# A change to a kernel

A Trainium2 kernel in raw Bass. Each change is traced through the code before it is run; then its result is given, and at the end why.

## The inputs

From the reference program:

~~~python
D_MODEL = 2048
BATCH = 1
SEQ = 256
DEPTH = 1
MIX_WIDTH = D_MODEL
ATTN_WIDTH = MIX_WIDTH // 2
LRU_WIDTH = MIX_WIDTH - ATTN_WIDTH
HEAD_DIM = 64
N_Q_HEADS = ATTN_WIDTH // HEAD_DIM
N_KV_HEADS = 4
Q_PER_KV = N_Q_HEADS // N_KV_HEADS
WINDOW = 128
BLOCK = 128
ROPE_THETA = 10000.0
LRU_BLOCK = 64
N_LRU_BLOCKS = LRU_WIDTH // LRU_BLOCK
CONV_WIDTH = 4
CONV_PAD_LEFT = 2
CONV_PAD_RIGHT = CONV_WIDTH - 1 - CONV_PAD_LEFT
LRU_C = 8.0
PEER_HEADS = 8
PEER_QDIM = 256
PEER_HALF = PEER_QDIM // 2
N_KEYS = 128
N_EXPERTS = N_KEYS * N_KEYS
PEER_TOPK = 16
PEER_CHUNK = 128
EPS = 1e-6
NEG = -1e30
Q_COLS = N_Q_HEADS * HEAD_DIM
KV_COLS = N_KV_HEADS * HEAD_DIM
IN_COLS = Q_COLS + 2 * KV_COLS + 2 * LRU_WIDTH
DEPTH_2 = 2
N_A_LAYERS = DEPTH_2 // 2
N_B_LAYERS = DEPTH_2 - N_A_LAYERS
SSD_EXPAND = 2
SSD_D_INNER = SSD_EXPAND * D_MODEL
SSD_HEAD_DIM = 64
SSD_N_HEADS = SSD_D_INNER // SSD_HEAD_DIM
SSD_N_GROUPS = 8
SSD_HEADS_PER_GROUP = SSD_N_HEADS // SSD_N_GROUPS
def setup_inputs(seed=0):
    out = dict(first_inputs(seed))
    for name, value in second_inputs(seed + 1).items():
        if name != "x":
            out[name + "_2"] = value
    return out
def setup_inputs(seed=0):
    import zlib
    import numpy as np
    out = dict(_drawn_inputs(seed))
    spreads = {}
    factors = {'sink': 8.0,
     'fwd_ba': 8.0,
     'fwd_bx': 8.0,
     'bwd_ba': 8.0,
     'bwd_bx': 8.0,
     'g_attn_out': 4.927,
     'g_lru_out': 5.356,
     'g_ffn': 8.0,
     'ada_b_2': 6.647,
     'ln_g_2': 3.938,
     'ln_b_2': 4.016,
     'a_conv_b_2': 8.0,
     'a_D_2': 8.0,
     'a_norm_g_2': 8.0}
    for name, (base, spread) in spreads.items():
        noise = np.random.default_rng([zlib.crc32(name.encode()), seed]).standard_normal(out[name].shape)
        drawn = base * np.exp(spread * noise) if base else spread * noise
        out[name] = __import__('jax').numpy.asarray(drawn.astype(out[name].dtype))
    for name, factor in factors.items():
        out[name] = (out[name] * factor).astype(out[name].dtype)
    return out
~~~

## The kernel

This version passes the check below. Parts that the changes do not touch are left out, as marked.

~~~python
from contextlib import ExitStack
import numpy as np
import concourse.bass as bass
from concourse import mybir
ALU = mybir.AluOpType
ACT = mybir.ActivationFunctionType
AX = mybir.AxisListType
F32 = mybir.dt.float32
F32R = mybir.dt.float32r
BF16 = mybir.dt.bfloat16
U32 = mybir.dt.uint32
ds = bass.ds
P = 128
S = 256
TT = S // P
D = 2048
KC = D // P
TILE = 1024
# ... lines 19 to 30 left out
EB = NK // QUARTERS
ADA = 512
# ... lines 33 to 70 left out
FIRST_BODY = {}
BODIES = 0
for _name, _n in STREAM:
    FIRST_BODY[_name] = BODIES
# ... lines 75 to 90 left out
        self.eng, self.sem, self.n = eng, sem, 0
# ... lines 92 to 111 left out
def build(nc, a, out):
    ctx = ExitStack()
    with ctx:
# ... lines 115 to 119 left out
        def sem(name):
            if name not in names:
                names[name] = ctx.enter_context(nc.semaphore(name))
            return names[name]
        PS = psum("PS", [P, 8, 512])
        X = sb("X", [P, TT, D])
# ... lines 126 to 151 left out
        stat = sb("stat", [P, 16])
# ... lines 153 to 234 left out
        xbc = sb("xbc", [P, BC, S], F32, ssd)
# ... lines 236 to 278 left out
        ada_k = sb("ada_k", [P, 3, ADA], F32, segments)
        ada_acc_k = sb("ada_acc_k", [P, 3, ADA], F32, segments)
# ... lines 281 to 295 left out
        hi_done, lo_done, tile_used = sem("hi_done"), sem("lo_done"), sem("tile_used")
# ... lines 297 to 301 left out
        ACT_BLOCKS = {"gate": 0, "w_pq": 8, "up0": 24, "up1": 56, "up2": 88, "up3": 120, "z": 152, "k2": 184, "q2": 208}
# ... lines 303 to 342 left out
        def tile_source(name, j, u, half=0):
# ... lines 344 to 349 left out
        def _(sp):
            sp.dma_start(X[:, 0, :], a["x"][:, 0, :]).then_inc(x_loaded[0], 16)
            sp.dma_start(pc[:, :], a["pc"]).then_inc(params_loaded, 16)
            sp.dma_start(X[:, 1, :], a["x"][:, 1, :]).then_inc(x_loaded[1], 16)
# ... lines 354 to 384 left out
            for n, (tt, columns) in enumerate(((0, slice(0, TILE)), (0, slice(TILE, D)), (1, slice(0, TILE)),
                                               (1, slice(TILE, TILE + 512)), (1, slice(TILE + 512, D)))):
                sp.wait_ge(sem("out_ready"), n + 1)
                sp.dma_start(out[:, tt, columns], X[:, tt, columns]).then_inc(sem("stored"), 16)
            sp.wait_ge(sem("stored"), 80)
        @block.gpsimd
        def _(pool):
# ... lines 392 to 400 left out
            def low(body, u):
                pool.wait_ge(hi_done, 4 * body + u + 1)
                pool.tensor_tensor(w_lo[:, u, :], raw[:, u, :], w_hi[:, u, :].bitcast(F32), ALU.subtract)\
                    .then_inc(lo_done, 1)
# ... lines 405 to 418 left out
            def ada_tile(stage, segment, k, q, slot, buffer):
                pool.wait_ge(sem(f"ada_used{slot}"), k + (ADA_LOADS[stage, slot] + 1))
                pool.dma_start(buffer[:, slot, :], a["ada_w"][3 * k + (48 * segment + q)])\
                    .then_inc(sem(f"ada_loaded{slot}"), 16)
# ... lines 423 to 425 left out
            for quarter in range(1, QUARTERS):
# ... lines 427 to 429 left out
                down = f"down{quarter - 1 if quarter < 3 else 3}"
# ... lines 431 to 433 left out
            pool.dma_start(row[:, :], a["rows"][0].partition_broadcast(P)).then_inc(sem("rows_loaded"), 16)
# ... lines 435 to 461 left out
            for r in range(2):
                pool.dma_start(a_rows[:, r, :], a["rows"][1 + r].partition_broadcast(P)).then_inc(sem("rows_loaded"), 16)
            pool.dma_start(cd[:, :], a["cd"]).then_inc(sem("distances_loaded"), 16)
            with pool.Fori(0, 16) as k:
                ada_tiles("kv2", k, ada_k)
# ... lines 467 to 473 left out
        def _(pe):
# ... lines 475 to 507 left out
            def channel_blocks(name, free, before):
                with pe.Fori(0, NB[name]) as j:
                    for b in range(2):
                        pe.wait_ge(free, 2 * j + before + b + 1)
# ... lines 512 to 528 left out
            def turned_pair(name, rows):
                n = TURNS[name]
                def turn_chunk(c):
                    if c % 4 == 0:
                        pe.wait_ge(sem("rows_scaled"), 4 * n + c // 4 - 3)
                        pe.wait_ge(sem("rows_scaled_too"), 4 * n + c // 4 - 3)
                    if c >= 6:
                        pe.wait_ge(xt_lo_done, KC * n + c - 5)
                    for tt in range(TT):
                        last = pe.transpose(turned_at(name, c)[:, tt * P:tt * P + P], rows[:, tt, c * P:c * P + P], ident)
                    last.then_inc(xt_turned, 1)
                def chunk_products(c):
# ... lines 541 to 545 left out
                    for b in range(2):
                        u = 2 * b + h
                        last = wide_pair(PAIR_BANKS[name][b], w_hi[:, u, w], w_lo[:, u, w], c)
                        if b == 0 and c % 8 == 7:
# ... lines 550 to 561 stand in the diff
                start = 2
                for end, work in between:
                    if end > start:
                        with pe.Fori(start, end) as j:
                            for b in range(2):
                                pe.wait_ge(free, 2 * j + before + b + 1)
# ... lines 568 to 570 left out
                with pe.Fori(start, NB[name]) as j:
                    for b in range(2):
                        pe.wait_ge(free, 2 * j + before + b + 1)
# ... lines 574 to 599 left out
            def first_turn():
                for c in range(KC):
                    if c >= 8:
                        pe.wait_ge(xt_lo_done, c - 7)
                    for tt in range(TT):
                        last = pe.matmul(PS[:, c % 8, tt * P:tt * P + P], X[:, tt, c * P:c * P + P], diag[:, tt, :],
# ... lines 606 to 706 left out
            def recurrent_sum():
                pe.wait_ge(sem("y_low"), LC)
                pe.wait_ge(sem("lru_squared"), 1)
# ... lines 710 to 722 stand in the diff
                                  skip_group_check=True)
                        pe.matmul(o, y_lo[:, m, t_], w_hi[:, t % 4, c], start=False, stop=False,
                                  skip_group_check=True)
                        last = pe.matmul(o, y_hi[:, m, t_], w_lo[:, t % 4, c], start=False, stop=m == 15,
                                         skip_group_check=True)
                return last
# ... lines 729 to 738 left out
            for t in range(30):
                if t == 16:
                    pe.wait_ge(sem("lru_root"), 1)
                out_tile(t).then_inc(tile_used, 1)
                if t == 4:
# ... lines 744 to 751 stand in the diff
            turned_pair("w_pq", x_rows)
            pe.wait_ge(act_free, 2 + ACT_BLOCKS["w_pq"])
# ... lines 754 to 801 left out
            def up_stage(quarter, n_before):
# ... lines 803 to 813 left out
                if quarter > 1:
                    pe.wait_ge(sem("peer_added"), 2 * quarter - 2)
# ... lines 816 to 828 stand in the diff
                                  skip_group_check=True)
                        pe.matmul(o, st(st_lo, st2_lo, u)[:, t], w_hi[:, u, c], start=False, stop=False,
                                  skip_group_check=True)
                        last = pe.matmul(o, st(st_hi, st2_hi, u)[:, t], w_lo[:, u, c], start=False, stop=stop,
                                         skip_group_check=True)
                return last
            def down_stage(quarter, n_before, spreading, sums):
                down = f"down{quarter}"
# ... lines 837 to 839 left out
                def body(j, half, **at_end):
                    for u in range(4):
# ... lines 842 to 844 left out
                        down_tile(down, j, u, half).then_inc(tile_used, 1)
                def first_body(half):
                    for u in range(4):
                        last_block = None
                        if half == 0 and u == 0 and quarter < 3:
                            last_block = 2 + ACT_BLOCKS[f"up{quarter + 1}"] + EB
                        down_tile(down, 8 * half, u, half, start=u == 0, last_block=last_block).then_inc(tile_used, 1)
# ... lines 852 to 862 left out
                for u in range(4):
                    if spreading and u < 2:
                        spread_parts(14 + u, n_before, u, 4 + 2 * u)
                    down_tile(down, 7, u, 0, stop=u == 3).then_inc(tile_used, 1)
# ... lines 867 to 875 left out
                for u in range(4 if quarter < 3 else 2):
                    if spreading and u % 2 == 0:
                        spread_parts(30 + u // 2, n_before, u // 2, u)
                    down_tile(down, 15, u, 1, stop=u == 3).then_inc(tile_used, 1)
# ... lines 880 to 887 stand in the diff
            down_stage(1, 0, False, 2)
# ... lines 889 to 895 stand in the diff
                step_product()
# ... lines 897 to 934 left out
            def y_pair(b):
# ... lines 936 to 942 left out
                for rows, k, m in heads:
                    pe.matmul(PS[rows, 5 + b % 2, 0:S], xd[:, g % 2, 0, k:k + 64], ex[:, m, 0:S], start=True, stop=False,
                              skip_group_check=True)
                for rows, k, m in heads:
                    pe.matmul(PS[rows, 5 + b % 2, P:S], xd[:, g % 2, 1, k:k + 64], ex[:, m, S:S + P],
# ... lines 948 to 1015 left out
            norm_tile(63, (0,)).then_inc(sem("first_rows"), 1)
# ... lines 1017 to 1020 left out
            wide_blocks("k2", sem("halves_added"), WIDE["k2"])
            ada_sum("a_out", 3, ada_acc_a)
            pe.wait_ge(sem("halves_added"), 2 + WIDE["k2"] + 24)
# ... lines 1024 to 1047 left out
            def head_scores(h, groups):
# ... lines 1049 to 1054 left out
                pe.wait_ge(act_free, 2 + ACT_BLOCKS["q2"] + 3 * h + groups[-1] + 1)
# ... lines 1056 to 1101 left out
            def out_tile(i, rows=range(TT)):
                part, pair = OUT_TILES[i]
                pe.wait_ge(lo_done, 4 * FIRST_BODY["b_out"] + i + 1)
                pe.wait_ge(sem("o_low"), 2 * pair + 2)
                for k in range(2):
                    chunk = 2 * pair + k
                    for tt in rows:
                        o, t, c = PS[:, 2 * part + tt, :], slice(tt * P, tt * P + P), slice(k * 512, k * 512 + 512)
                        pe.matmul(o, o_hi[:, chunk, t], w_hi[:, i % 4, c], start=chunk == 0, stop=False,
                                  skip_group_check=True)
                        pe.matmul(o, o_lo[:, chunk, t], w_hi[:, i % 4, c], start=False, stop=False,
                                  skip_group_check=True)
                        last = pe.matmul(o, o_hi[:, chunk, t], w_lo[:, i % 4, c], start=False, stop=chunk == DH - 1,
                                         skip_group_check=True)
                return last
            pe.wait_ge(act_free, 2 + ACT_BLOCKS["q2"] + 24)
            for i in range(14):
                if i == 3:
                    pe.wait_ge(sem("dist_added"), DH)
                out_tile(i).then_inc(tile_used, 1)
# ... lines 1122 to 1127 left out
            out_tile(14, (0,))
            out_tile(15, (0,)).then_inc(sem("first_rows"), 1)
            out_tile(14, (1,)).then_inc(tile_used, 1)
            out_tile(15, (1,)).then_inc(tile_used, 1)
        @block.scalar
        def _(act):
            def high(body, u, first=False):
                act.wait_ge(raw_loaded[u], 16 * (body + 1))
                if not first:
                    act.wait_ge(tile_used, 4 * body + u - 3)
                act.activation(w_hi[:, u, :], raw[:, u, :], ACT.Copy).then_inc(hi_done, 1)
            def half_out(name, i, b, bank=None):
                act.wait_ge(sem("halves_added"), i + (WIDE[name] + 1))
# ... lines 1141 to 1150 stand in the diff
                        if u % 2 == 1:
                            act.wait_ge(tile_used, 4 * (j + FIRST_BODY[name]) + u + 1)
                            half_out(name, 2 * j + u // 2, u // 2).then_inc(sem("half_out"), 1)
                            act.sem_inc(act_free, 1)
                        high(j + FIRST_BODY[name] + 1, u)
            def bodies(name, evac=None, start=0, n=None, last=False):
                n = NB[name] if n is None else n
                with act.Fori(start, start + n) as j:
                    for u in range(4):
                        if not last:
                            high(j + FIRST_BODY[name] + 1, u)
# ... lines 1162 to 1164 left out
            def first_turned(ahead):
                for c in range(KC):
                    ahead(c)
# ... lines 1168 to 1170 left out
            def scaled_rows(name, rows, c):
                for piece in ROWS_AT.get(c, ()):
                    columns = slice(piece * 512, piece * 512 + 512)
                    act.activation(rows[:, 0, columns], X[:, 0, columns], ACT.Copy, scale=stat[:, 12:13])\
                        .then_inc(sem("rows_scaled"), 1)
            def high_ahead(name, c):
                if c == 14:
                    high(FIRST_BODY[name] + 1, 0)
            def balanced(name, scale, bias, ahead):
                n = TURNS[name]
                for c in range(KC):
                    ahead(c)
# ... lines 1183 to 1192 left out
            def first_root():
                act.activation(stat[:, 10:11], stat[:, 11:12], ACT.Sqrt)
# ... lines 1195 to 1197 left out
            for tt in range(TT):
                act.wait_ge(x_loaded[tt], 16)
                act.activation(PS[:, 0:4, :].rearrange("p b n -> p (b n)"), X[:, tt, :], ACT.Square,
                               accum_out=stat[:, tt:tt + 1]).then_inc(sem("x_squared"), 1)
                act.wait_ge(sem("x_squared"), tt + 1)
            act.wait_ge(params_loaded, 16)
            root(stat[:, 2:4], stat[:, 0:2], 1.0 / D, "eps").then_inc(sem("rms_root"), 1)
            def first_high(c):
                if c % 4 == 2:
                    high(0, c // 4, first=True)
# ... lines 1208 to 1269 left out
            def probs(n):
# ... lines 1271 to 1274 left out
                for i in range(4):
                    last = act.activation(pr[:, i, :], sc[:, i, :], ACT.Exp, bias=sm[:, n, 0, i:i + 1],
                                          accum_out=sm[:, n, 2, i:i + 1])
# ... lines 1278 to 1284 left out
            def row_squares(tt):
                act.wait_ge(sem("attn_out"), 4 * tt + 4)
                act.activation(y_scrap, yn[:, tt, :], ACT.Square, accum_out=stat[:, tt:tt + 1])\
# ... lines 1288 to 1311 left out
            root(stat[:, 2:4], stat[:, 0:2], 1.0 / QC, "eps").then_inc(sem("rms_root"), 1)
# ... lines 1313 to 1323 left out
            def half_squares(tt, half, before=0):
                act.wait_ge(sem("x_half"), before + 2 * half + tt + 1)
# ... lines 1326 to 1331 stand in the diff
                    act.wait_ge(sem("y_mixed"), 1)
                    act.activation(rr[:, 1, :, :], convT[:, :, :], ACT.Square).then_inc(sem("lru_squared"), 1)
# ... lines 1334 to 1338 left out
                if t in (20, 21):
# ... lines 1340 to 1352 stand in the diff
                               scale=pc[:, PC["g_ffn"] + c:PC["g_ffn"] + c + 1]).then_inc(xt_hi_done, 1)
# ... lines 1354 to 1357 left out
            for tt in range(TT):
                for u in (2 * tt, 2 * tt + 1):
                    high(FIRST_BODY["up0"] + 1, u)
# ... lines 1361 to 1379 left out
            def up_stage(quarter):
# ... lines 1381 to 1384 left out
                if quarter > 1:
                    act.wait_ge(stage_lo_done, CHUNKS[f"down{quarter - 2}"] + 2 * EB)
                with act.Fori(0, 15) as j:
                    for u in range(4):
                        high(j + (f + 1), u)
                        if u % 2 == 1:
                            gelu(2 * j + u // 2, u // 2, j + f)
                high(f + 16, 0)
                high(f + 16, 1)
# ... lines 1394 to 1397 left out
                high(f + 16, 2)
                high(f + 16, 3)
                gelu(31, 1, f + 15)
            def down_stage(quarter, more=False):
                f = FIRST_BODY[f"down{quarter}"]
                def body(j, first_chunk):
                    for u in range(4):
                        high(j + (f + 1), u)
# ... lines 1406 to 1408 left out
                body(7, 0)
# ... lines 1410 to 1416 stand in the diff
                for u in range(4 if quarter < 3 else 2):
                    high(f + 16, u)
# ... lines 1419 to 1425 left out
            down_stage(1)
# ... lines 1427 to 1443 stand in the diff
            def silu(i, b):
# ... lines 1445 to 1447 left out
            def convolved_body(j, ahead=None, banks=(0, 1)):
                for u in range(4):
                    if u % 2 == 1:
                        act.wait_ge(tile_used, 4 * j + (4 * FIRST_BODY["xbc"] + u + 1))
                        half_out("xbc", 2 * j + u // 2, u // 2, banks[u // 2]).then_inc(sem("half_out"), 1)
                    if banks == (0, 1) or u:
                        high(j + (FIRST_BODY["xbc"] + 1), u)
                    if ahead and u == 3:
                        ahead()
# ... lines 1457 to 1475 left out
            act.activation(stat[0:SHEADS, 12:13], pc[0:SHEADS, PC["a_log"]:PC["a_log"] + 1], ACT.Exp)\
# ... lines 1477 to 1495 left out
            def squares(g, chunks, gated):
                act.wait_ge(sem("y_gated"), gated)
                return act.activation(sq[:, chunks, :], xbc[:, 4 * g + chunks.start:4 * g + chunks.stop, :], ACT.Square)
# ... lines 1499 to 1542 left out
            root(stat[:, 6:8], a_moments[:, :, 1], 1.0, "ln_eps").then_inc(sem("ln_root"), 1)
# ... lines 1544 to 1583 left out
            def head_exp(h):
                act.wait_ge(sem("head_max"), h + 1)
                act.activation(sc2[:, 0:384], sc2[:, 0:384], ACT.Exp, bias=sm2[:, h % 2, 2:3],
                               accum_out=sm2[:, h % 2, 4:5])
                act.activation(sc2[:, 384:1152], sc2[:, 384:1152], ACT.Exp, bias=sm2[:, h % 2, 3:4],
                               accum_out=sm2[:, h % 2, 5:6]).then_inc(sem("head_exp"), 1)
# ... lines 1590 to 1621 left out
            root(stat[:, 6:8], moments[:, :, 1], 1.0, "ln_eps").then_inc(sem("ln_root"), 1)
        @block.vector
        def _(dve):
            link = Chain(dve, dve_link)
            def low(body, u):
                dve.wait_ge(hi_done, 4 * body + u + 1)
                dve.tensor_tensor(w_lo[:, u, :], raw[:, u, :], w_hi[:, u, :].bitcast(F32), ALU.subtract)\
                    .then_inc(lo_done, 1)
# ... lines 1630 to 1680 left out
            def row_scales(n):
                dve.wait_ge(sem("rms_root"), n + 2)
                dve.reciprocal(stat[:, 12:14], stat[:, 2:4]).then_inc(sem("rstd_done"), 1)
# ... lines 1684 to 1717 left out
            dve.memset(stat[:, 11:12], 1.0).then_inc(sem("root_operand"), 1)
# ... lines 1719 to 1791 left out
            def maxima(n):
# ... lines 1793 to 1803 left out
                link(dve.tensor_reduce(sm[:, n, 0, :], sc[:, :, :], AX.X, ALU.max))
# ... lines 1805 to 1842 left out
                dve.tensor_tensor(y_lo[:, LC + c, :], convT[:, c, :], y_hi[:, LC + c, :].bitcast(F32), ALU.subtract)\
                    .then_inc(sem("y_low"), 1)
# ... lines 1845 to 1850 stand in the diff
                low(f + t // 4, t % 4)
                if t == 4:
# ... lines 1853 to 1859 left out
                if t in (17, 18):
                    if t == 17:
                        dve.wait_ge(tile_used, 4 * FIRST_BODY["w_out"] + 16)
# ... lines 1863 to 1888 stand in the diff
            bodies("w_pq", queries, 1, NB["w_pq"] - 1)
# ... lines 1890 to 1935 left out
            for h in range(2):
# ... lines 1937 to 1939 left out
                link(dve.tensor_reduce(slots[:, h, :, :], match, AX.X, ALU.add))
            dve.wait_ge(sem("pick_exp"), 1)
            link(dve.tensor_reduce(rsum[:, :], pick[:, :, :], AX.X, ALU.add))
# ... lines 1943 to 1953 left out
            for slot in range(3):
                dve.sem_inc(sem(f"ada_used{slot}"), 1)
# ... lines 1956 to 1973 left out
            def apply_parts(n, n_before, quarter, b, bank):
# ... lines 1975 to 1978 left out
                dve.tensor_reduce(gate_sum[:, b, :, :], parts, AX.X, ALU.add).then_inc(sem("gates_summed"), 1)
                dve.wait_ge(sem("gates_summed"), n + (n_before + 1))
                dve.tensor_tensor(x, x, gate_sum[:, b, :, :], ALU.mult).then_inc(sem("gates_applied"), 1)
            def ada_product(stage, k, slot, buffer, acc):
                n = ADA_LOADS[stage, slot]
                dve.wait_ge(sem(f"ada_loaded{slot}"), 16 * k + 16 * (n + 1))
                dve.wait_ge(sem(f"ada_used{slot}"), k + (n + 1))
                dve.scalar_tensor_tensor(acc[:, slot, :], buffer[:, slot, :], silu_c[:, ds(k, 1)], acc[:, slot, :],
                                         ALU.mult, ALU.add).then_inc(sem(f"ada_used{slot}"), 1)
# ... lines 1988 to 1991 left out
            def up_stage(quarter, n_before, next_spread=None):
                f = FIRST_BODY[f"up{quarter}"]
                down = f"down{quarter - 1}"
                link(dve.memset(acc_up[:, :, :], 0.0))
                def body(j):
                    for u in range(4):
                        low(j + (f + 1), u)
# ... lines 1999 to 2001 left out
                        else:
                            ada_product(f"up{quarter}", j, u // 2, ada, acc_up)
# ... lines 2004 to 2010 left out
                low(f + 16, 0)
                for b in range(2):
                    apply_parts(30 + b, n_before, quarter - 1, b, 2 + 2 * b)
                low(f + 16, 1)
# ... lines 2015 to 2017 left out
                for slot in range(2):
                    ada_product(f"up{quarter}", 15, slot, ada, acc_up)
# ... lines 2020 to 2022 left out
                low(f + 16, 2)
                low(f + 16, 3)
            def stage_hid(quarter, chunk, seq, u):
                dve.wait_ge(stage_hi_done, seq + (CHUNKS[f"down{quarter}"] + 1))
                dve.tensor_tensor(st(st_lo, st2_lo, u), one(hid[quarter % 2], chunk), st(st_hi, st2_hi, u).bitcast(F32),
                                  ALU.subtract).then_inc(stage_lo_done, 1)
            def add_half(quarter, half):
                dve.wait_ge(tile_used, 4 * (FIRST_BODY[f"down{quarter}"] + 8 * half + 8))
                if quarter:
                    dve.wait_ge(sem("peer_added"), 2 * quarter - 1 + half)
# ... lines 2033 to 2039 stand in the diff
                    x = X[:, tt, half * TILE:half * TILE + TILE]
                    last = dve.tensor_tensor(x, x, banks(4 * half + 2 * tt, 2), ALU.add)
                last.then_inc(sem("peer_added"), 1)
            def down_stage(quarter, n_before=0, spreading=False, sums=None, products=True, next_spread=None, more=False):
                f = FIRST_BODY[f"down{quarter}"]
                if products:
                    link(dve.memset(acc_down[:, :, :], 0.0))
                def body(j, first_chunk, half, last_spread=False):
                    for u in range(4):
                        low(j + (f + 1), u)
# ... lines 2050 to 2057 left out
                        if products and u:
                            ada_product(f"down{quarter}", j, u - 1, ada, acc_down)
# ... lines 2060 to 2074 left out
                if spreading:
                    low(f + 16, 0)
# ... lines 2077 to 2079 left out
                for u in range(4 if quarter < 3 else 2):
                    if not (spreading and u == 0):
                        low(f + 16, u)
                    if more:
                        stage_hid(quarter + 1, u, u, u)
                    if products and u:
                        ada_product(f"down{quarter}", 15, u - 1, ada, acc_down)
                    if next_spread and u in (1, 2):
                        key_rows(u - 1, *next_spread, u - 1)
# ... lines 2089 to 2101 stand in the diff
            dve.wait_ge(lo_done, 4 * (FIRST_BODY["up0"] + POOL_BODIES + 1))
            with dve.Fori(POOL_BODIES, NB["up0"]) as j:
                for u in range(4):
                    low(j + (FIRST_BODY["up0"] + 1), u)
# ... lines 2106 to 2109 left out
            down_stage(1, sums=2, next_spread=(2 * EB, 2 * EB))
            up_stage(3, 2 * EB, next_spread=(3 * EB, 3 * EB))
# ... lines 2112 to 2119 stand in the diff
            row_scales(2)
            dve.wait_ge(sem("gain_done"), 1)
            def last_down_work(c):
                scaled_rows("xbc", X, c)
                if c == 5:
                    low(FIRST_BODY["xbc"], 3)
                if c in (10, 12):
                    ada_product("down3", 15, c // 2 - 4, ada, acc_down)
# ... lines 2128 to 2136 left out
                    dve.wait_ge(tile_used, 4 * j + (4 * FIRST_BODY["xbc"] + 2 * b + 2))
# ... lines 2138 to 2142 left out
            def rows_scaled(tt):
# ... lines 2144 to 2147 left out
                dve.tensor_tensor(X[:, tt, :], X[:, tt, :], row[:, :], ALU.mult).then_inc(sem("x3_done"), 1)
# ... lines 2149 to 2161 left out
            link(dve.tensor_scalar(stat[hp, 13:14], stat[hp, 12:13], -1.0, None, ALU.mult))
            convolved_body(3)
            link(dve.tensor_scalar(dtp[:, 0, :], dts[:, 0, :], stat[hp, 13:14], None, ALU.mult))
# ... lines 2165 to 2247 left out
            for n in range(SHEADS):
# ... lines 2249 to 2260 left out
                low(FIRST_BODY["z"] + n // 4 + 1, n % 4)
                if n % 4 and n < 62:
                    ada_product("z", n // 4, n % 4 - 1, ada_z, ada_acc_z)
# ... lines 2264 to 2280 left out
            ada_product("z", 15, 1, ada_z, ada_acc_z)
            ada_product("z", 15, 2, ada_z, ada_acc_z)
# ... lines 2283 to 2288 left out
            A_PARTS = ((0, 1024, 0, 2), (1024, 512, 4, 1), (1536, 512, 6, 1))
            def part_product(part, tt):
# ... lines 2291 to 2297 stand in the diff
            def part_added(part, tt):
                first, n, bank, step = A_PARTS[part]
                x = X[:, tt, first:first + n]
                link(dve.scalar_tensor_tensor(x, x, ALPHA, a_product[:, tt, 0:n], ALU.mult, ALU.add))
            def part_moments(part, tt):
                first, n, bank, step = A_PARTS[part]
                for c in range(first // 512, (first + n) // 512):
                    link.post(dve.bn_stats(a_bn[:, tt, c, :], X[:, tt, c * 512:c * 512 + 512]))
# ... lines 2306 to 2312 left out
            for i in range(4 * NB["a_out"]):
# ... lines 2314 to 2317 left out
                if i < 62:
                    low(f + 1 + i // 4, i % 4)
# ... lines 2320 to 2327 left out
                for _ in range(products_at[i]):
                    ada_product("a_out", products // 3, products % 3, ada_a, ada_acc_a)
# ... lines 2330 to 2341 left out
            link(dve.reciprocal(stat[:, 8:10], stat[:, 6:8]))
            dve.scalar_tensor_tensor(stat[:, 2:4], a_moments[:, :, 0], -1.0, stat[:, 8:10], ALU.mult, ALU.mult)\
                .then_inc(sem("ln_scale"), 1)
            def normed_rows(c):
                for piece in ROWS_AT.get(c, ()):
                    columns = slice(piece * 512, piece * 512 + 512)
                    dve.tensor_scalar(X[:, 1, columns], X[:, 1, columns], stat[:, 9:10], stat[:, 3:4], ALU.mult, ALU.add)\
# ... lines 2349 to 2359 stand in the diff
                dve.wait_ge(sem("rows_scaled_too"), 12)
                link(dve.tensor_tensor(X[:, tt, :], X[:, tt, :], a_rows[:, 0, :], ALU.mult))
                last = dve.tensor_tensor(X[:, tt, :], X[:, tt, :], a_rows[:, 1, :], ALU.add)
# ... lines 2363 to 2366 left out
            def product_bodies(name, start, end, first_k):
                with dve.Fori(start, end) as j:
                    if name in WIDE:
                        link.loop_from(j, start, 2)
                    for u in range(4):
                        low(j + FIRST_BODY[name] + 1, u)
                        if u % 2 == 1 and name in WIDE:
                            halves_added(name, one(k2T, 2 * j + u // 2), 2 * j + u // 2, u // 2)
                        if u:
                            ada_product("kv2", j + first_k, u - 1, ada_k, ada_acc_k)
# ... lines 2377 to 2387 stand in the diff
            rows_applied(1)
            product_bodies("k2", 6, 12, 0)
# ... lines 2390 to 2403 left out
            for t in range(16, 48):
                low(f + t // 4, t % 4)
# ... lines 2406 to 2417 left out
            def head_maxima(h):
# ... lines 2419 to 2437 left out
                link.post(dve.tensor_reduce(sm2[:, r, 0:1], sc2[:, 0:384], AX.X, ALU.max))
                link(dve.tensor_reduce(sm2[:, r, 1:2], sc2[:, 384:1152], AX.X, ALU.max))
# ... lines 2440 to 2457 left out
            for i in range(24):
# ... lines 2459 to 2465 left out
                low(f + i // 2, 2 * (i % 2))
                low(f + i // 2, 2 * (i % 2) + 1)
            f = FIRST_BODY["b_out"]
            def part_products(part, rows=range(TT)):
                c = slice(part * 512, part * 512 + 512)
                if part == 0:
# ... lines 2472 to 2478 stand in the diff
            def part_sums(part, rows=range(TT)):
                c = slice(part * 512, part * 512 + 512)
                link.wait()
                for tt in rows:
                    link.post(dve.scalar_tensor_tensor(X[:, tt, c], X[:, tt, c], ALPHA, last_product[:, tt, :],
                                                       ALU.mult, ALU.add))
            def part_stats(part, rows=range(TT)):
                c = slice(part * 512, part * 512 + 512)
                link.wait()
                for tt in rows:
                    link.post(dve.bn_stats(bn[:, tt, part, :], X[:, tt, c]))
# ... lines 2490 to 2492 left out
            for i in range(12):
                low(f + 1 + i // 4, i % 4)
# ... lines 2495 to 2515 left out
            link(dve.tensor_scalar(stat[:, 2:4], moments[:, :, 0], -1.0, None, ALU.mult))
            dve.wait_ge(sem("rows_loaded"), 80)
            def centred(tt, half):
                c = slice(half * TILE, half * TILE + TILE)
                link.post(dve.scalar_tensor_tensor(X[:, tt, c], X[:, tt, c], stat[:, 2 + tt:3 + tt], last_rows[:, 0, c],
                                                   ALU.add, ALU.mult))
            def finished(tt, c):
                dve.scalar_tensor_tensor(X[:, tt, c], X[:, tt, c], stat[:, 8 + tt:9 + tt], last_rows[:, 1, c],
# ... lines 2524 to 2527 left out
            link(dve.reciprocal(stat[:, 8:10], stat[:, 6:8]))
            finished(0, slice(0, TILE))
            finished(0, slice(TILE, D))
# ... lines 2531 to 2533 left out
            finished(1, slice(0, TILE))
            finished(1, slice(TILE, TILE + 512))
# ... lines 2536 to 2614 left out
    half = HD // 2
# ... lines 2616 to 2648 left out
~~~

## The check

Each version is built for the chip and then run in the instruction-level simulator with its race detector on. The run must end, and the outputs must be finite and agree with the reference within bounds. A version can fail by a data race, a semaphore race, a deadlock, NaN or inf, wrong values, a read of memory that it has not written, or a refusal by the build. The simulator fills memory that was never written with NaN and refuses most reads of bytes that still belong to an earlier tile. The race detector takes semaphore waits and drains, with what follows from them, as order. Queue order serves between TensorE's matmuls and transposes, except in the row-tile case below; on another engine it does not order a compute instruction's write after an earlier compute instruction's read, whatever the distance. It also counts as data races, when nothing orders them, two engines on one PSUM bank and 32-partition quadrant, reads included; two matmuls from different row tiles of one tiling mode into one bank and quadrant; and two Pool instructions in which different Q7 cores both read or both write the same 16 partitions, the cores being counted from each operand's start partition. A wait on an engine's compute instruction covers its earlier compute instructions. Most reads of SBUF or PSUM bytes last written under another tensor's name are refused, padding included.

## Change 1, to the kernel above

~~~diff
--- before.py
+++ after.py
@@ -550,12 +550,13 @@
                             last.then_inc(tile_used, 1)
                     if c == KC - 1:
                         last.then_inc(tile_used, 2)
-                for c in range(6):
+                for c in range(4):
                     turn_chunk(c)
                 for c in range(KC):
                     chunk_products(c)
-                    if c + 6 < KC:
-                        turn_chunk(c + 6)
+                    for ahead in ((4, 5) if c == 0 else (c + 5,)):
+                        if ahead < KC:
+                            turn_chunk(ahead)
             def wide_blocks(name, free, before, between=()):
                 for b in range(2):
                     wide_block(name, 1, b)
@@ -710,13 +711,13 @@
                 for c in range(LC):
                     last = pe.matmul(PS[:, 7, 0:S], ones, rr[:, 1, c, :], start=c == 0, stop=c == LC - 1)
                 last.then_inc(sem("lru_summed"), 1)
-            def out_tile(t, rows=range(TT)):
+            def out_tile(t, rows=range(TT), groups=range(2)):
                 half, m = t // 16, t % 16
                 pe.wait_ge(lo_done, 4 * FIRST_BODY["w_out"] + t + 1)
                 if half == 0:
                     pe.wait_ge(sem("y_low"), m + 1)
                 for tt in rows:
-                    for g in range(2):
+                    for g in groups:
                         o = PS[:, 4 * half + 2 * tt + g, :]
                         t_, c = slice(tt * P, tt * P + P), slice(g * 512, g * 512 + 512)
                         pe.matmul(o, y_hi[:, m, t_], w_hi[:, t % 4, c], start=m == 0, stop=False,
@@ -744,8 +745,10 @@
                     recurrent_sum()
             out_tile(30, (0,))
             out_tile(31, (0,)).then_inc(sem("first_rows"), 1)
-            out_tile(30, (1,)).then_inc(tile_used, 1)
-            out_tile(31, (1,)).then_inc(tile_used, 1)
+            out_tile(30, (1,), (0,))
+            out_tile(31, (1,), (0,)).then_inc(sem("first_rows"), 1)
+            out_tile(30, (1,), (1,)).then_inc(tile_used, 1)
+            out_tile(31, (1,), (1,)).then_inc(tile_used, 1)
             pe.wait_ge(sem("x_half"), 3)
             spare_products(28, 4)
             pe.wait_ge(sem("x1_done"), 1)
@@ -816,13 +819,13 @@
                     ada_sum(f"down{quarter - 2}", 3, acc_down)
                 with pe.Fori(1, 16) as j:
                     spread_body(j)
-            def down_tile(name, j, u, half, start=False, stop=False, last_block=None, rows=(1, 0)):
+            def down_tile(name, j, u, half, start=False, stop=False, last_block=None, rows=(1, 0), groups=range(2)):
                 pe.wait_ge(lo_done, 4 * (j + FIRST_BODY[name]) + u + 1)
                 pe.wait_ge(stage_lo_done, 4 * j + (CHUNKS[name] + u + 1))
                 for tt in rows:
                     if tt == 0 and last_block:
                         pe.wait_ge(act_free, last_block)
-                    for g in range(2):
+                    for g in groups:
                         o = PS[:, 4 * half + 2 * tt + g, :]
                         t, c = slice(tt * P, tt * P + P), slice(g * 512, g * 512 + 512)
                         pe.matmul(o, st(st_hi, st2_hi, u)[:, t], w_hi[:, u, c], start=start, stop=False,
@@ -880,8 +883,10 @@
                 if quarter == 3:
                     down_tile(down, 15, 2, 1, rows=(0,))
                     down_tile(down, 15, 3, 1, stop=True, rows=(0,)).then_inc(sem("first_rows"), 1)
-                    down_tile(down, 15, 2, 1, rows=(1,)).then_inc(tile_used, 1)
-                    down_tile(down, 15, 3, 1, stop=True, rows=(1,)).then_inc(tile_used, 1)
+                    down_tile(down, 15, 2, 1, rows=(1,), groups=(0,))
+                    down_tile(down, 15, 3, 1, stop=True, rows=(1,), groups=(0,)).then_inc(sem("first_rows"), 1)
+                    down_tile(down, 15, 2, 1, rows=(1,), groups=(1,)).then_inc(tile_used, 1)
+                    down_tile(down, 15, 3, 1, stop=True, rows=(1,), groups=(1,)).then_inc(tile_used, 1)
             up_stage(1, 0)
             down_stage(0, 0, False, 1)
             up_stage(2, EB)
@@ -889,7 +894,7 @@
             up_stage(3, 2 * EB)
             down_stage(2, 3 * EB, True, None)
             down_stage(3, 0, False, 3)
-            pe.wait_ge(sem("x_half"), 7)
+            pe.wait_ge(sem("x_half"), 8)
             spare_products(28, 4)
             turned_pair("xbc", X)
             def step_and_modulation():
@@ -1141,10 +1146,10 @@
                 return act.activation(second_half[:, b, :], PS[:, b if bank is None else bank, S:2 * S], ACT.Copy)
             def wide_bodies(name):
                 for b in range(2):
+                    high(FIRST_BODY[name] + 1, b + 1)
                     act.wait_ge(tile_used, 4 * FIRST_BODY[name] + 2 * b + 2)
                     half_out(name, b, b, PAIR_BANKS[name][b]).then_inc(sem("half_out"), 1)
                     act.sem_inc(act_free, 1)
-                    high(FIRST_BODY[name] + 1, b + 1)
                 high(FIRST_BODY[name] + 1, 3)
                 with act.Fori(1, NB[name]) as j:
                     for u in range(4):
@@ -1326,6 +1331,10 @@
                 act.activation(PS[:, 2 * tt:2 * tt + 2, :].rearrange("p b n -> p (b n)"),
                                X[:, tt, half * TILE:half * TILE + TILE], ACT.Square,
                                accum_out=stat[:, 14 * half + tt:14 * half + tt + 1]).then_inc(sem("x_squared"), 1)
+            def quarter_squares(g, before=0):
+                act.wait_ge(sem("x_half"), before + 4 + g)
+                act.activation(PS[:, 2 + g, :], X[:, 1, TILE + 512 * g:TILE + 512 * g + 512], ACT.Square,
+                               accum_out=stat[:, 15 - 10 * g:16 - 10 * g]).then_inc(sem("x_squared"), 1)
             for t in range(30):
                 high(f + t // 4, t % 4)
                 if t == 1:
@@ -1340,13 +1349,15 @@
                     half_squares(t - 20, 0)
             half_squares(0, 1)
             high(f + 7, 2)
-            half_squares(1, 1)
-            act.wait_ge(sem("sums_added"), 1)
+            for g in range(2):
+                quarter_squares(g)
+            act.wait_ge(sem("sums_added"), 2)
             root(stat[:, 2:4], stat[:, 0:2], 1.0 / D, "eps").then_inc(sem("rms_root"), 1)
-            high(f + 7, 3)
             act.wait_ge(sem("rstd_done"), 3)
             for c in range(KC):
                 scaled_rows("w_pq", x_rows, c)
+                if c == 1:
+                    high(f + 7, 3)
                 high_ahead("w_pq", c)
                 act.wait_ge(xt_turned, KC + c + 1)
                 act.activation(xt_hi[:, c, :], turned_at("w_pq", c), ACT.Identity,
@@ -1410,7 +1421,7 @@
                 if quarter == 3:
                     body(8, 4)
                     for tt in range(TT):
-                        half_squares(tt, 0, 4)
+                        half_squares(tt, 0, 5)
                     first_root()
                 with act.Fori(9 if quarter == 3 else 8, 15) as j:
                     body(j, 4 * j - 28)
@@ -1427,17 +1438,19 @@
             up_stage(3)
             down_stage(2, more=True)
             down_stage(3)
-            half_squares(0, 1, 4)
+            half_squares(0, 1, 5)
             high(FIRST_BODY["xbc"], 2)
-            half_squares(1, 1, 4)
-            act.wait_ge(sem("sums_added"), 2)
+            for g in range(2):
+                quarter_squares(g, 5)
+            act.wait_ge(sem("sums_added"), 4)
             root(stat[:, 2:4], stat[:, 0:2], 1.0 / D, "eps").then_inc(sem("rms_root"), 1)
-            high(FIRST_BODY["xbc"], 3)
             act.wait_ge(sem("mod_done"), 6)
             act.wait_ge(sem("gain_done"), 1)
             act.wait_ge(sem("rstd_done"), 4)
             def final_rows(c):
                 scaled_rows("xbc", X, c)
+                if c == 1:
+                    high(FIRST_BODY["xbc"], 3)
                 high_ahead("xbc", c)
             balanced("xbc", gain, mod[:, 0:KC], final_rows)
             act.sem_inc(sem("conv_read"), 2)
@@ -1845,6 +1858,15 @@
             def add_columns(tt, half):
                 x = X[:, tt, half * TILE:half * TILE + TILE]
                 dve.tensor_tensor(x, x, banks(4 * half + 2 * tt, 2), ALU.add).then_inc(sem("x_half"), 1)
+            def add_quarter(g):
+                x = X[:, 1, TILE + 512 * g:TILE + 512 * g + 512]
+                dve.tensor_tensor(x, x, PS[:, 6 + g, :], ALU.add).then_inc(sem("x_half"), 1)
+            def sums_added(n):
+                dve.wait_ge(sem("x_squared"), 5 * n + 1)
+                dve.tensor_tensor(stat[:, 0:2], stat[:, 0:2], stat[:, 14:16], ALU.add).then_inc(sem("sums_added"), 1)
+                dve.wait_ge(sem("sums_added"), 2 * n - 1)
+                dve.wait_ge(sem("x_squared"), 5 * n + 2)
+                dve.tensor_tensor(stat[:, 1:2], stat[:, 1:2], stat[:, 5:6], ALU.add).then_inc(sem("sums_added"), 1)
             f = FIRST_BODY["w_out"] + 1
             dve.wait_ge(lo_done, 4 * f)
             for t in range(30):
@@ -1863,26 +1885,26 @@
                     add_columns(t - 17, 0)
             dve.wait_ge(sem("first_rows"), 1)
             add_columns(0, 1)
+            dve.wait_ge(sem("first_rows"), 2)
+            add_quarter(0)
             dve.wait_ge(tile_used, 4 * FIRST_BODY["w_out"] + 32)
-            add_columns(1, 1)
+            add_quarter(1)
             low(f + 7, 2)
-            dve.wait_ge(sem("x_half"), 4)
+            dve.wait_ge(sem("x_half"), 5)
             dve.sem_inc(sem("x1_done"), 1)
-            dve.wait_ge(sem("x_squared"), 6)
-            dve.tensor_tensor(stat[:, 0:2], stat[:, 0:2], stat[:, 14:16], ALU.add).then_inc(sem("sums_added"), 1)
+            sums_added(1)
             row_scales(1)
             for c in range(KC):
                 scaled_rows("w_pq", x_rows, c)
                 if c == 5:
                     low(f + 7, 3)
-                if c == 15:
-                    low(f + 8, 0)
                 dve.wait_ge(xt_hi_done, KC + c + 1)
                 dve.scalar_tensor_tensor(xt_lo[:, c, :], turned_at("w_pq", c), pc[:, PC["g_ffn"] + c:PC["g_ffn"] + c + 1],
                                          xt_hi[:, c, :].bitcast(F32), ALU.mult, ALU.subtract).then_inc(xt_lo_done, 1)
+            low(f + 8, 0)
             for b in range(2):
+                low(f + 8, b + 1)
                 halves_added("w_pq", pqT[:, b, :], b, b, PAIR_BANKS["w_pq"][b])
-                low(f + 8, b + 1)
             low(f + 8, 3)
             queries = lambda i, b: halves_added("w_pq", one(pqT, i), i, b)
             queries.links = 1
@@ -2033,7 +2055,7 @@
                 if quarter == 3:
                     for tt in range(TT):
                         add_columns(tt, half)
-                    dve.wait_ge(sem("x_half"), 2 * half + 6)
+                    dve.wait_ge(sem("x_half"), 2 * half + 7)
                     dve.sem_inc(sem("peer_added"), 1)
                     return
                 for tt in (1, 0):
@@ -2089,13 +2111,15 @@
                 if quarter < 3:
                     add_half(quarter, 1)
                     return
-                dve.wait_ge(sem("first_rows"), 2)
+                dve.wait_ge(sem("first_rows"), 3)
                 dve.wait_ge(sem("peer_added"), 6)
                 add_columns(0, 1)
+                dve.wait_ge(sem("first_rows"), 4)
+                add_quarter(0)
                 dve.wait_ge(tile_used, 4 * FIRST_BODY["xbc"])
-                add_columns(1, 1)
+                add_quarter(1)
                 low(FIRST_BODY["xbc"], 2)
-                dve.wait_ge(sem("x_half"), 8)
+                dve.wait_ge(sem("x_half"), 10)
                 dve.sem_inc(sem("peer_added"), 1)
             for r in range(2):
                 key_rows(r, 0, 0, r, first=True)
@@ -2112,8 +2136,7 @@
             dve.wait_ge(act_free, 2 + ACT_BLOCKS["up3"] + EB)
             down_stage(2, 3 * EB, spreading=True, products=False, more=True)
             down_stage(3, sums=3)
-            dve.wait_ge(sem("x_squared"), 10)
-            dve.tensor_tensor(stat[:, 0:2], stat[:, 0:2], stat[:, 14:16], ALU.add).then_inc(sem("sums_added"), 1)
+            sums_added(2)
             dve.wait_ge(sem("mod_done"), 6)
             dve.tensor_tensor(gain[:, :], mod[:, 16:32], pc[:, PC["g_final"]:PC["g_final"] + KC], ALU.mult)\
                 .then_inc(sem("gain_done"), 1)
@@ -2291,7 +2314,7 @@
                 first, n, bank, step = A_PARTS[part]
                 dve.wait_ge(sem("gate_loaded"), 16)
                 if part == 2 and tt == 0:
-                    dve.wait_ge(sem("first_rows"), 3)
+                    dve.wait_ge(sem("first_rows"), 5)
                 else:
                     dve.wait_ge(tile_used, 4 * f + (32, 48, 64)[part])
                 link(dve.tensor_tensor(a_product[:, tt, 0:n], banks(bank + step * tt, step), a_gate[:, first:first + n], ALU.mult))
@@ -2349,11 +2372,9 @@
                         .then_inc(sem("rows_scaled_too"), 1)
                 if c in (0, 5):
                     low(f + 16, 3 if c else 2)
-                if c == 15:
-                    low(f + 17, 0)
             dve.wait_ge(sem("ln_scale"), 1)
             balanced("k2", pc[:, PC["ln_g"]:PC["ln_g"] + KC], pc[:, PC["ln_b"]:PC["ln_b"] + KC], normed_rows)
-            link(dve.memset(ada_acc_k[:, :, :], 0.0))
+            low(FIRST_BODY["k2"] + 1, 0)
             def rows_applied(tt):
                 dve.wait_ge(sem("rows_loaded"), 48)
                 dve.wait_ge(sem("rows_scaled"), 12)
@@ -2377,11 +2398,12 @@
                 if name in WIDE:
                     link.end(end - start)
             for b in range(2):
+                low(FIRST_BODY["k2"] + 1, b + 1)
                 halves_added("k2", k2T[:, b, :], b, b, PAIR_BANKS["k2"][b])
-                low(FIRST_BODY["k2"] + 1, b + 1)
-                ada_product("kv2", 0, b, ada_k, ada_acc_k)
             low(FIRST_BODY["k2"] + 1, 3)
-            ada_product("kv2", 0, 2, ada_k, ada_acc_k)
+            link(dve.memset(ada_acc_k[:, :, :], 0.0))
+            for slot in range(3):
+                ada_product("kv2", 0, slot, ada_k, ada_acc_k)
             product_bodies("k2", 1, 3, 0)
             rows_applied(0)
             product_bodies("k2", 3, 6, 0)
@@ -2472,7 +2494,7 @@
                     dve.wait_ge(sem("gate_loaded"), 32)
                 for tt in rows:
                     if part == 3 and tt == 0:
-                        dve.wait_ge(sem("first_rows"), 4)
+                        dve.wait_ge(sem("first_rows"), 6)
                     else:
                         dve.wait_ge(tile_used, 4 * f + (7, 8, 12, 16)[part])
                     link.post(dve.tensor_tensor(last_product[:, tt, :], PS[:, 2 * part + tt, :], gate_row[:, c], ALU.mult))
~~~

### Trace

1. Hunks in order.
- PE `turned_pair`: turns 0–3 first, 4 and 5 after product 0, then c+5; `rows_scaled`, `xt_lo_done`, `xt_turned`.
- PE `out_tile`: `groups` argument; the w_out tail splits banks 6 and 7 and adds a `first_rows` increment.
- PE `down_tile`: the same for quarter 3; `x_half` wait 7→8.
- ACT `wide_bodies`: `high(F+1, b+1)` moves ahead of `half_out`.
- ACT `quarter_squares`: scrap in banks 2, 3; sums into `stat[:, 15]`, `stat[:, 5]`; `x_squared`.
- ACT w_pq and xbc: `sums_added` 2 and 4; `high(.., 3)` moves to c == 1; `before` 4→5.
- DVE `add_quarter` (banks 6, 7), `sums_added`; new counts for `x_half` and `first_rows`.
- DVE: `low(.., 0)` moves after the w_pq and k2 chunk loops; `low(b+1)` moves ahead of `halves_added`; the `ada_acc_k` memset moves later.

2. Do the counts agree? `first_rows` increments: w_out 1, 2; down3 3, 4; `norm_tile` 5; b_out 6. The DVE waits read 1, 2, 3, 4, 5, 6. `x_half`: w_out columns (0,0)=1, (1,0)=2, (0,1)=3, quarters 4, 5; down3 6, 7, 8, quarters 9, 10. `half_squares(tt, 0, 5)` waits 6, 7 and `add_half` waits 7. `half_squares(0, 1, 5)` and PE wait 8. `quarter_squares(g, 5)` waits 9, 10. `x_squared`: 2 at the start, then 3, 4, 5, quarters 6, 7; next 8, 9, 10, quarters 11, 12. `sums_added(1)` waits 6 and 7, `sums_added(2)` 11 and 12. `sums_added` reaches 2, then 4, as ACT expects. All match.

3. Is bank 6 read while PE writes it? `add_quarter(0)` follows `first_rows` 2, carried by `out_tile(31, (1,), (0,))`, the last write of bank 4+2+0 = 6. PE then writes only bank 7, which `add_quarter(1)` reads after `tile_used` 4F+32. Per bank the order is still tile 30, then 31 with the stop. `tile_used` moves with the last readers of slots 2 and 3. Down3 repeats this with `first_rows` 4.

4. Do ACT's scrap writes collide? Quarter g writes bank 2+g, within the banks 2–3 that `half_squares(1, 1)` wrote. DVE's read of those banks gave `x_half` 2, below the wait of 4. ACT's earlier write there, `half_squares(1, 0)`, is a write after a write on one engine. `spare_products(28, 4)` follows `x_half` 3 (8 later), that is after `add_columns(0, 1)` read banks 4–5; its body is left out. The turns follow `rows_scaled`, which follows `root` and thus `sums_added` 2 and both quarter squares.

5. Is `stat[:, 5]` free and ordered? No printed line uses columns 4–5, though `root`'s body is left out. ACT writes it before `x_squared` 7, and DVE reads it after that wait. The second add reads `stat[:, 1]` after `sums_added` 2n−1, the first add's completion. The rewrite in round two comes after ACT's wait on `sums_added` 2. Column 1 ends as 1024 + 512 + 512 squares, the full row. A read at `x_squared` 6 concurrent with quarter 1 touches columns 0, 1, 14, 15 against column 5, which are disjoint.

6. Does the late `high(f + 7, 3)` close a cycle? It waits `tile_used` 4F+32 in w_out terms, already given, and sits after `scaled_rows(.., 1)`. DVE's `low(f + 7, 3)` at c == 5 needs it, and ACT passes c == 1 with only turn 0. Slot 3 is u = 2·1+1, used from chunk 8. `hi_done` keeps the order slot 2, slot 3, then slot 0 at c == 14. No cycle arises from this move.

7. Can PE's turns outrun `rows_scaled`? The product waits are left out; product c needs ACT's and DVE's chunk c at the earliest. New order: T0–T3, P0, T4, T5, P1, T6, …; P(k) is followed by T(k+5). T4 needs piece 1, T8 piece 2 and follows P3, T12 piece 3 and follows P7. Old order: T4 preceded P0, T8 followed P2, T12 followed P6. ACT calls `scaled_rows(c)` before waiting on turn c, as before, and by PE's new order pieces 1, 2 and 3 are needed later than before. `ROWS_AT` is left out, but a later need adds no cycle. ACT waiting on turn c needs P(c−5), hence chunk c−5, already done. `xt_lo_done` KC·n+c−5 still guards slot reuse at distance 6, and `xt_turned` counts stay in order.

8. Is `high(F+1, 0)` at c == 14 still reachable? It waits `tile_used` 4F+1, given at P7 for b == 0. P7 needs chunk 7 only. T14 follows P9, T15 follows P10. It is reachable, as is `low(f + 8, 0)` after the loop.

9. Do the earlier `high(F+1, b+1)` calls hang? By the diff, `tile_used` counts 4F+1 at P7 (slot 0), 4F+2 at P15 b == 0 (slot 1), and +2 to 4F+4 at the end of P15. `high(F+1, 1)` waits 4(F+1)+1−3 = 4F+2, the same value as the following wait. At that point slot 1's last reader has completed. `high(F+1, 2)` waits 4F+3, met by the jump to 4F+4, and the old code used the same value. `high` also waits on `raw_loaded`, whose refill is left out; raw slot 1 was last read by `low(F, 1)`, long done. DVE's `low(F+1, 1)` needs `high(F+1, 1)`, which now precedes `half_out` b=0, then `halves_added` b=0. `low(F+1, 2)` needs `high(F+1, 2)`, which follows `half_out` b=0, whose `halves_added` wait of 0+WIDE+1 was met before DVE's b=0 add in the old order too. `half_out` b=1 waits WIDE+2, which its own add cannot give, so at most the b=0 add, issued earlier. No cycle.

10. Do all users of the turned pair agree? The w_pq and k2 DVE sides moved together with `wide_bodies`. The xbc DVE side is left out and unchanged. On PE it sees only later turns. `low` keeps slot order 3, 0, 1, 2, 3, so `lo_done` counts are unchanged, and each `w_lo` write follows `hi_done`, hence `tile_used`.

11. Is `ada_acc_k` cleared before use? `link(dve.memset(...))` now directly precedes the three products with k = 0, and the link orders them. The buffer keeps its name. The memset only comes later, after the waits inside `balanced`, so any earlier tenant of those bytes is at least as finished. Slots 0, 1, 2 keep their `ada_used` order. The chain's link count is unchanged apart from position.

12. DVE neighbours: `add_quarter(0)` and `(1)` write disjoint X columns 1024–1535 and 1536–2047 of row tile 1, each with one PSUM input. `x1_done` and `peer_added` follow waits on `x_half` 5 and 10. In down3 `peer_added` 6 precedes them, covering earlier adds.

13. No fault follows from the printed lines. The riskiest new access is DVE's read of bank 6, closed by `dve.wait_ge(sem("first_rows"), 2)`; next is `stat[:, 5]`, closed by the `x_squared` 5n+2 wait. The remaining risk lies in left-out code (`spare_products`, `root`), as a race. The forecast is a pass.

Verdict before the run: it passes the check (chance of passing: 80 in 100).

### Result

The version passed the check. It also gave the right result on a Trainium2 chip.

## Why change 1 passed

A near version deadlocked:

~~~text
DeadlockException: Deadlock detected!
simulate(): machine quiescent with 7 timeline(s) still parked — deadlock:
  The program has branches, so an instruction said to be still to come may never run.
  Core 0: DVE is stuck at I-21051 (TensorTensor, kernel.py:1866): x_squared (Sem211) is 12 and must be >= 13. Everything found on this core that adds to it has run; ACT I-15548 (Activation, kernel.py:1336) is the last in program order.
[cut]
~~~

From that version to this one:

~~~diff
--- before.py
+++ after.py
@@ -1863,8 +1863,8 @@
                 dve.tensor_tensor(x, x, PS[:, 6 + g, :], ALU.add).then_inc(sem("x_half"), 1)
             def sums_added(n):
-                dve.wait_ge(sem("x_squared"), 6 * n + n // 2)
+                dve.wait_ge(sem("x_squared"), 5 * n + 1)
                 dve.tensor_tensor(stat[:, 0:2], stat[:, 0:2], stat[:, 14:16], ALU.add).then_inc(sem("sums_added"), 1)
                 dve.wait_ge(sem("sums_added"), 2 * n - 1)
-                dve.wait_ge(sem("x_squared"), 6 * n + n // 2 + 1)
+                dve.wait_ge(sem("x_squared"), 5 * n + 2)
                 dve.tensor_tensor(stat[:, 1:2], stat[:, 1:2], stat[:, 5:6], ALU.add).then_inc(sem("sums_added"), 1)
             f = FIRST_BODY["w_out"] + 1
@@ -2376,5 +2376,4 @@
             balanced("k2", pc[:, PC["ln_g"]:PC["ln_g"] + KC], pc[:, PC["ln_b"]:PC["ln_b"] + KC], normed_rows)
             low(FIRST_BODY["k2"] + 1, 0)
-            link(dve.memset(ada_acc_k[:, :, :], 0.0))
             def rows_applied(tt):
                 dve.wait_ge(sem("rows_loaded"), 48)
@@ -2402,7 +2401,8 @@
                 low(FIRST_BODY["k2"] + 1, b + 1)
                 halves_added("k2", k2T[:, b, :], b, b, PAIR_BANKS["k2"][b])
-                ada_product("kv2", 0, b, ada_k, ada_acc_k)
             low(FIRST_BODY["k2"] + 1, 3)
-            ada_product("kv2", 0, 2, ada_k, ada_acc_k)
+            link(dve.memset(ada_acc_k[:, :, :], 0.0))
+            for slot in range(3):
+                ada_product("kv2", 0, slot, ada_k, ada_acc_k)
             product_bodies("k2", 1, 3, 0)
             rows_applied(0)
~~~

The fragile place is the recount of `x_squared`. Replacing `half_squares(1, 1)` by two `quarter_squares` makes each round five increments instead of four. By the code: 2 from the first squares, 3 to 5 from `half_squares`, quarters 6 and 7; then 8 to 10, quarters 11 and 12. In `sums_added(n)`, `dve.wait_ge(sem("x_squared"), 5 * n + 1)` and `5 * n + 2` give 6, 7 and 11, 12: the completions that write `stat[:, 15]` and `stat[:, 5]`.

The near version used `6 * n + n // 2` and that plus 1. For n = 1 this also gives 6 and 7; for n = 2 it gives 13 and 14. The message matches: DVE is stuck at I-21051, `x_squared` is 12 and must be >= 13, and ACT I-15548 is the last adder. The rule comes from the code and the message: a wait above the total of all increments is never met. The Trainium skill, "Debugging Trainium Hangs", lists unsatisfiable semaphore waits as a cause of hangs; no run of the near version on a chip is shown.

The other risk, DVE reading bank 6 before PE's last write of it, is closed by the `first_rows` waits 2 and 4, carried by the last matmul into bank 6.

The trace in hindsight. The forecast was right. Step 2 decided it by counting `x_squared` to 12 and matching the waits 6, 7, 11, 12. Step 3 closed bank 6.

No step's conclusion is shown false. Step 10 is wrong in one detail: it calls the xbc DVE side left out, though `last_down_work`, with `low(FIRST_BODY["xbc"], 3)` at c == 5, is printed.

Among the steps resting on left-out lines: 2 (any other `first_rows` or `x_squared` adders), 4 (`spare_products`; ACT's repeated scrap write to banks 2–3 got no closing line), 5 (`root`, columns 4–5), 7 and 8 (product waits; in 7 also `ROWS_AT`), 9 (raw refill, WIDE count), 10 (the rest of the xbc DVE side), 11 (earlier tenant, `Chain`). The pass with the race detector settles these for the check, and the message shows that nothing adds to `x_squared` beyond 12 while DVE waits at the second `sums_added`.

To carry over. When one incrementing instruction is split into two and the waits are folded into a formula in n, list the semaphore's running count and evaluate the formula at every call, since a wrong formula can agree at n = 1 and exceed the total at n = 2.
